# A change to a kernel

A Trainium2 kernel in raw Bass. Each change is traced through the code before it is run; then its result is given, and at the end why.

## The inputs

From the reference program:

~~~python
D_MODEL = 1024
BATCH = 1
SEQ = 512
DEPTH = 1
GRID_W = 64
CTX_LEN = 256
F_GROUPS = 4
F_GROUP_DIM = 128
F_WIDTH = F_GROUPS * F_GROUP_DIM
DN_HEADS = 8
DN_HEAD_DIM = 128
DN_WIDTH = DN_HEADS * DN_HEAD_DIM
DN_CHUNK = 64
SHORT_CONV = 5
N_DIR = 2
N_BRANCH = 2
COL_A = 0
COL_B = COL_A + N_DIR * DN_HEADS
COL_K = COL_B + N_DIR * DN_HEADS
COL_V = COL_K + DN_WIDTH
COL_Q = COL_V + DN_WIDTH
COL_Z = COL_Q + DN_WIDTH
COL_F = COL_Z + DN_WIDTH
COL_G = COL_F + F_WIDTH
IN_COLS = COL_G + N_BRANCH * D_MODEL
PEER_HEADS = 8
PEER_N_KEYS = 128
PEER_EXPERTS = PEER_N_KEYS * PEER_N_KEYS
PEER_KEY_DIM = 256
PEER_TOPK = 16
PEER_TOKEN_BLOCK = 128
N_MOD = 6
DEEPNORM_ALPHA = (2 * DEPTH) ** 0.25
DEEPNORM_BETA = (8 * DEPTH) ** -0.25
LN_EPS = 1e-6
RMS_EPS = 1e-6
L2_EPS = 1e-6
kernel_name = "hybrid_fnet_deltanet_peer_dit_layer"
_drawn_inputs = setup_inputs
def setup_inputs(seed: int = 0) -> dict:
    key = jax.random.key(seed)
    ks = jax.random.split(key, 20)
    def nrm(k, shape, s):
        return jax.random.normal(k, shape, jnp.float32) * s
    dir_shape = (DEPTH, N_DIR, DN_HEADS)
    dt = jnp.exp(jax.random.uniform(ks[9], dir_shape, jnp.float32, math.log(1e-3), math.log(1e-1)))
    return {
        'x': nrm(ks[0], (BATCH, SEQ, D_MODEL), 1.0),
        'c': nrm(ks[1], (BATCH, D_MODEL), 1.0),
        'ctx': nrm(ks[2], (BATCH, CTX_LEN, D_MODEL), 1.0),
        'c_ctx': nrm(ks[3], (D_MODEL,), 1.0),
        'w_ada': nrm(ks[4], (DEPTH, D_MODEL, N_MOD * D_MODEL), 0.5 * D_MODEL ** -0.5),
        'b_ada': nrm(ks[5], (DEPTH, N_MOD * D_MODEL), 0.02),
        'w_in': nrm(ks[6], (DEPTH, D_MODEL, IN_COLS), D_MODEL ** -0.5),
        'conv_w': nrm(ks[7], (DEPTH, SHORT_CONV, 3 * DN_WIDTH), SHORT_CONV ** -0.5),
        'a_log': jnp.log(jax.random.uniform(ks[8], dir_shape, jnp.float32, 1.0, 16.0)),
        'dt_bias': dt + jnp.log(-jnp.expm1(-dt)),
        'dn_norm_w': 1.0 + nrm(ks[10], (DEPTH, DN_HEAD_DIM), 0.02),
        'w_four': nrm(ks[11], (DEPTH, F_WIDTH, D_MODEL), F_WIDTH ** -0.5),
        'w_dn': nrm(ks[12], (DEPTH, DN_WIDTH, D_MODEL), DN_WIDTH ** -0.5),
        'w_out': nrm(ks[13], (DEPTH, D_MODEL, D_MODEL), DEEPNORM_BETA * D_MODEL ** -0.5),
        'ln_g': 1.0 + nrm(ks[14], (DEPTH, 2, D_MODEL), 0.02),
        'ln_b': nrm(ks[15], (DEPTH, 2, D_MODEL), 0.02),
        'peer_w_query': nrm(ks[16], (DEPTH, D_MODEL, PEER_HEADS * PEER_KEY_DIM), D_MODEL ** -0.5),
        'peer_sub_keys': nrm(ks[17], (DEPTH, PEER_HEADS, 2, PEER_N_KEYS, PEER_KEY_DIM // 2),
                             (PEER_KEY_DIM // 2) ** -0.5),
        'peer_u': nrm(ks[18], (DEPTH, PEER_EXPERTS, D_MODEL), D_MODEL ** -0.5),
        'peer_v': nrm(ks[19], (DEPTH, PEER_EXPERTS, D_MODEL), DEEPNORM_BETA * PEER_HEADS ** -0.5),
    }
def setup_inputs(seed=0):
    import zlib
    import numpy as np
    out = dict(_drawn_inputs(seed))
    spreads = {}
    factors = {'ctx': 8.0,
     'c_ctx': 8.0,
     'b_ada': 6.666,
     'a_log': 5.816,
     'dt_bias': 3.064,
     'dn_norm_w': 8.0}
    for name, (base, spread) in spreads.items():
        noise = np.random.default_rng([zlib.crc32(name.encode()), seed]).standard_normal(out[name].shape)
        drawn = base * np.exp(spread * noise) if base else spread * noise
        out[name] = __import__('jax').numpy.asarray(drawn.astype(out[name].dtype))
    for name, factor in factors.items():
        out[name] = (out[name] * factor).astype(out[name].dtype)
    return out
~~~

## The kernel

This version passes the check below. Parts that the changes do not touch are left out, as marked.

~~~python
import math
from contextlib import ExitStack
import numpy as np
import concourse.bass as bass
from concourse import mybir
F32 = mybir.dt.float32
F32R = mybir.dt.float32r
U32 = mybir.dt.uint32
ACT = mybir.ActivationFunctionType
ALU = mybir.AluOpType
AX = mybir.AxisListType
P = 128
D = 1024
KB = D // P
SEQ, CTX, GRID_W = 512, 256, 64
LAT = SEQ // P
CT = CTX // P
NCH = CT + LAT
H = 8
NDIR = 2
NU = NCH * NDIR
NG = NU // 4
TAPS = 5
# ... lines 24 to 29 left out
L2_EPS = 1e-6
# ... lines 31 to 35 left out
T_HEAD = 0
T_F = T_HEAD + 4 * H
T_FOUR = T_F + FG
T_MERGE = T_FOUR + 4
T_OUT = T_MERGE + 3 * KB
T_QUERY = T_OUT + KB
# ... lines 42 to 50 left out
ADA_FIRST = 2 * KB
ADA_ALL = 6 * KB
C_ID = 0
# ... lines 54 to 56 left out
C_ONE = C_LVL + LEVELS * 2 * P
# ... lines 58 to 85 left out
def bc(ap, n):
    shape = [int(s) for s in ap.shape]
    return ap.unsqueeze(len(shape)).to_broadcast([*shape, n])
# ... lines 89 to 101 left out
def layer_kernel(nc, A, dbg=None):
    stack = ExitStack()
    with stack:
# ... lines 105 to 108 left out
        bank = [stack.enter_context(nc.psum_tensor(f"bank{i}", [P, 512], F32)) for i in range(8)]
        buf = Map(nc, (nc.sbuf_base + 31) // 32 * 32, nc.sbuf_usable_end)
# ... lines 111 to 114 left out
        lat_hi = buf("lat_hi", [KB, SEQ], F32R)
        lat_lo = buf("lat_lo", [KB, SEQ], F32R)
        mods = buf("mods", [ADA_ALL, 2])
        b_ada = buf("b_ada", [ADA_ALL])
# ... lines 119 to 126 left out
        ident = cst[:, C_ID:C_ID + P]
        ones = cst[:, C_ONE:C_ONE + P]
        iota = cst[:, C_IOTA:C_IOTA + P]
        def u_dir(d):
            return cst[:, C_U + d * P:C_U + (d + 1) * P]
        def neg_dir(d):
            return cst[:, C_NEG + d * P:C_NEG + (d + 1) * P]
        after = buf.branch()
        dn = buf("dn", [H, SEQ])
        fou = buf.branch()
        ctx_hi = buf("ctx_hi", [KB, CTX], F32R)
        ctx_lo = buf("ctx_lo", [KB, CTX], F32R)
        ada = buf("ada", [2, KB * P])
        beta = buf("beta", [H * NU])
        gall = buf("gall", [H * NU])
        gcum = buf("gcum", [H * NU])
        kds = buf("kds", [H * NU])
        egl = buf("egl", [H * NU])
        cw = buf("cw", [TAPS, 3 * H])
        nrm_w = buf("nrm_w", [1])
# ... lines 147 to 153 left out
        alog = inp("alog", [16])
        expa = inp("expa", [16])
        sp = [inp(f"sp{i}", [H * NU]) for i in range(18)]
        cv = buf("cv", [2, SEQ])
# ... lines 158 to 164 stand in the diff
        rno = buf("rno", [4])
        Kn = buf("Kn", [NCH, P])
        Qn = buf("Qn", [LAT, P])
        Vt = buf("Vt", [NCH, P])
# ... lines 169 to 171 left out
        eN = buf("eN", [NU, P])
        dY = buf("dY", [NU, P])
        Lt = buf("Lt", [NU, P])
        att = buf("att", [2, NDIR, 2 * P])
        kTs = buf("kTs", [NU, P])
        qTs = buf("qTs", [2, NDIR, 2 * P])
        Kd = buf("Kd", [NU, P])
        Rd = buf("Rd", [NDIR, P])
        Vn = buf("Vn", [NDIR, P])
# ... lines 181 to 189 stand in the diff
        fourT = fou("fourT", [KB, SEQ])
        mer = fou.branch()
        fT = fou("fT", [FG, SEQ])
        fab = fou("fab", [FG, LAT, 2 * P])
        dft = fou("dft", [2, LAT, SEQ])
        low = after.branch()
        low.at += 4 * H * SEQ
# ... lines 197 to 250 left out
        split_done = sem("split_done")
        nhalf_set = sem("nhalf_set")
        cond_done = sem("cond_done")
        ada_mm = sem("ada_mm")
        mods_done = sem("mods_done")
# ... lines 256 to 269 left out
        gate_done = sem("gate_done")
        proj = sem("proj")
        conv_tap = sem("conv_tap")
        conv = sem("conv")
        silu = sem("silu")
        z_done = sem("z_done")
        sq_done = sem("sq_done")
        ssq = sem("ssq")
        rr_done = sem("rr_done")
        rn_done = sem("rn_done")
        tr = sem("tr")
        kn = sem("kn")
        trb = sem("trb")
        knt = sem("knt")
        vev = sem("vev")
        gst_done = sem("gst_done")
        gbc = sem("gbc")
        egc = sem("egc")
        dm = sem("dm")
        edm = sem("edm")
        kd_done = sem("kd_done")
# ... lines 291 to 295 left out
        nn = sem("nn")
# ... lines 297 to 304 left out
        state = sem("state")
        o_done = sem("o_done")
        sqo = sem("sqo")
# ... lines 308 to 312 left out
        rbc_done = sem("rbc_done")
        on_done = sem("on_done")
        dn_done = sem("dn_done")
# ... lines 316 to 371 left out
        def units(t):
            return t[:, :, :].rearrange("p (g d c) n -> p g d c n", g=NG, d=NDIR)
        def unit(d, chunk):
            return (chunk // 2) * 4 + d * 2 + chunk % 2
        def walk(d):
# ... lines 377 to 382 stand in the diff
            return nc.tensor.matmul(out, lo, rh, start=False, stop=stop)
        def w_block(slot, k):
            c = slice(k * P, (k + 1) * P)
            return w_hi[:, slot, c], w_lo[:, slot, c]
        block = stack.enter_context(nc.Block())
        @block.sync
        def _(sp_):
            def load_w(n, slot):
                sp_.dma_start(raw[:, slot, :], A["w"][n]).then_inc(raw_full[slot], 16)
            def load_ada(m, slot):
                sp_.dma_start(ada[:, slot, :], A["w_ada"][m]).then_inc(ada_full[slot], 16)
            sp_.dma_start(cond[:, :, :], A["cond"]).then_inc(ld_cond, 16)
            sp_.dma_start(b_ada[:, :], A["b_ada"]).then_inc(ld_cond, 16)
            load_ada(0, 0)
            load_ada(1, 1)
            for t in range(NCH):
                src = A["ctx"][t * P:(t + 1) * P, :] if t < CT else A["x"][(t - CT) * P:(t - CT + 1) * P, :]
                sp_.dma_start(xin[:, t, :], src).then_inc(ld_x[t], 16)
            sp_.dma_start(cst[:, :], A["cst"]).then_inc(ld_cst, 16)
            sp_.dma_start(ab_w[:, :, :], A["ab_w"]).then_inc(ld_ab, 16)
            sp_.dma_start(dtb[:, :], A["dtb"].partition_broadcast(P)).then_inc(ld_ab, 16)
            sp_.dma_start(alog[:, :], A["alog"].partition_broadcast(P)).then_inc(ld_ab, 16)
            sp_.dma_start(cw[:, :, :], A["cw"]).then_inc(ld_head, 16)
            sp_.dma_start(nrm_w[:, :], A["nrm_w"]).then_inc(ld_head, 16)
            load_w(0, 0)
            load_w(1, 1)
            with sp_.Fori(1, ADA_FIRST // 2) as i:
# ... lines 410 to 419 stand in the diff
                sp_.wait_ge(split_done, i + (n + 1))
                load_w(i + (n + 2), n % 2)
# ... lines 422 to 428 stand in the diff
                next_w(0, T_QUERY + j)
            with sp_.Fori(1, PH) as i:
                for j in range(4):
                    next_w(i * 4, T_QUERY + j)
# ... lines 433 to 442 left out
            def load_gl(q, slot):
                sp_.dma_start(gl[:, slot, :, :], gu_dram.rearrange("(q i) p t -> q p i t", i=4)[q]).then_inc(gl_full[slot], 16)
# ... lines 445 to 450 left out
            for j in range(2):
                sp_.wait_ge(gu_st[j], PK // 2 * 16)
# ... lines 453 to 484 left out
        def _(act):
            def hi(n, i, m, slot):
                act.wait_ge(raw_full[slot % RAW], (i * m[0] + m[1]) * 16)
                nc.scalar.copy(w_hi[:, slot, :], raw[:, slot % RAW, :]).then_inc(hi_done, 1)
            act.wait_ge(ld_cond, 32)
            nc.scalar.activation(cond_s[:, :, :], cond[:, :, :], ACT.Silu).then_inc(cond_done, 1)
            act.wait_ge(ld_ab, 48)
            nc.scalar.copy(ab_hi[:, :, :], ab_w[:, :, :]).then_inc(ab_split, 1)
            nc.scalar.activation(expa[:, :], alog[:, :], ACT.Exp).then_inc(gate_act, 1)
            act.wait_ge(mods_done, 2)
            for k in range(KB):
# ... lines 496 to 498 left out
                for s, (src, n0, n1_) in enumerate(((bank[k % 2][:, :], CTX, CTX + SEQ),
                                                    (bank[2 + k % 2][:, 0:CTX], 0, CTX))):
                    nc.scalar.activation(hm[:, k % 2, n0:n1_], src, ACT.Identity, bias=mods[:, k, s:s + 1],
                                         scale=mods[:, KB + k, s:s + 1]).then_inc(hin_mod, 1)
                act.wait_ge(hin_mod, 2 * k + 2)
                nc.scalar.copy(lat_hi[:, k, :], hm[:, k % 2, CTX:]).then_inc(hin_hi, 1)
                nc.scalar.copy(ctx_hi[:, k, :], hm[:, k % 2, 0:CTX]).then_inc(hin_hi, 1)
            for j in range(RING):
                hi(j, 0, (0, j // 2 + 1), j)
            act.wait_ge(gate_step, 5)
            nc.scalar.activation(sp[3][:, :], sp[2][:, :], ACT.Exp).then_inc(gate_act, 1)
            nc.scalar.activation(sp[4][:, :], sp[1][:, :], ACT.Exp, scale=-1.0).then_inc(gate_act, 1)
            act.wait_ge(gate_done, 4)
# ... lines 512 to 518 stand in the diff
                    nc.scalar.activation(dst[:, a:b], cv[:, o % 2, 0:b - a], ACT.Silu).then_inc(silu, 1)
# ... lines 520 to 553 stand in the diff
            act.wait_ge(dn_done, H)
            act.dma_start(dft[:, :, :, :], A["dft"]).then_inc(ld_dft, 16)
            for m in range(FG):
                act.wait_ge(f_mm, m + 1)
                nc.scalar.copy(fT[:, m, :], bank[m % 2][:, :]).then_inc(f_ev, 1)
                hi_n(T_F + RING + m)
            for m in range(FG):
                act.wait_ge(fy_mm, m + 1)
                nc.scalar.copy(fy_hi[:, m, :], bank[6 + m % 2][:, :]).then_inc(fy_h, 1)
            for m in range(H):
                nc.scalar.copy(dn_hi[:, m, :], dn[:, m, :]).then_inc(dnh, 1)
            for m in range(KB):
                act.wait_ge(four_mm, m + 1)
                nc.scalar.copy(fourT[:, m, :], bank[m % 2][:, :]).then_inc(four_ev, 1)
                if m % 2:
                    hi_n(T_FOUR + RING + m // 2)
            act.wait_ge(dnl, H)
            act.dma_start(x1[:, :, :], A["x"].rearrange("(b p) n -> p b n", p=P)).then_inc(ld_res, 16)
            with act.Fori(0, 2) as i:
                for m in range(4):
# ... lines 574 to 579 left out
                    nc.scalar.copy(mg_hi[:, bass.ds(i * 4 + m, 1), :], ma[:, 2:3, :]).then_inc(mgh, 1)
# ... lines 581 to 584 left out
            for m in range(KB):
                act.wait_ge(out_mm, m + 1)
                nc.scalar.activation(yT[:, m, :], bank[m % 2][:, :], ACT.Copy,
                                     scale=mods[:, 2 * KB + m, 0:1]).then_inc(yt_done, 1)
                hi_n(T_OUT + RING + m)
            for k in range(KB):
# ... lines 591 to 593 left out
                nc.scalar.activation(h2[:, k % 2, :], bank[k % 2][:, :], ACT.Identity, bias=mods[:, 3 * KB + k, 0:1],
                                     scale=mods[:, 4 * KB + k, 0:1]).then_inc(h2_mod, 1)
# ... lines 596 to 642 left out
            def act_c(i, y):
                act.wait_ge(cf_done, i + (y + 1))
                nc.scalar.copy(c_hi[:, y % 4, :], cf[:, y % 2, :]).then_inc(ch, 1)
# ... lines 646 to 657 left out
            for k in range(KB):
                nc.scalar.activation(acc[:, k, :], bank[k][:, :], ACT.Copy, scale=mods[:, 5 * KB + k, 0:1]).then_inc(fin, 1)
        @block.gpsimd
        def _(pool):
            def lo(slot, *count):
                pool.wait_ge(hi_done, *count)
                nc.gpsimd.tensor_sub(w_lo[:, slot, :], raw[:, slot % RAW, :],
                                     w_hi[:, slot, :].bitcast(F32)).then_inc(split_done, 1)
            nc.gpsimd.memset(nhalf[:, :], -0.5).then_inc(nhalf_set, 1)
            pool.wait_ge(nhalf_set, 1)
            pool.wait_ge(ln_var, 1)
# ... lines 669 to 689 stand in the diff
                k4 = kTs[:, :, :].rearrange("p (g d c) n -> p g d (c n)", g=NG, d=NDIR)
                for d in range(NDIR):
                    nc.gpsimd.tensor_mul(k4[:, :, d, :], knT[:, :].rearrange("p (g n) -> p g n", g=NG),
                                         e4[:, :, d, :]).then_inc(kts, 1)
                pool.wait_ge(knt, h * 3 + 3)
# ... lines 695 to 704 stand in the diff
            for n_norm in (1, 2):
                pool.wait_ge(ln_var, n_norm + 1)
                nc.gpsimd.tensor_tensor(rstd[:, 0:LAT], vare[:, 0:LAT], nhalf[:, 0:LAT], ALU.pow).then_inc(ln_rstd, 1)
            with pool.Fori(0, (T_ALL - T_QUERY - RING) // 4) as i:
                for j in range(4):
                    lo(j, i * 4 + (T_QUERY + RING + 1 + j))
# ... lines 711 to 713 left out
        def _(dve):
# ... lines 715 to 727 left out
            nc.vector.tensor_scalar(vare[:, :], mv[:, :, 1], LN_EPS, None, ALU.add).then_inc(ln_var, 1)
# ... lines 729 to 775 left out
            for d in range(NDIR):
                nc.vector.tensor_tensor(gv(gall)[:, d], gv(sp[14])[:, d], over_units(expa, d),
                                        ALU.mult).then_inc(gate_done, 1)
            link(nc.vector.tensor_scalar(sp[15][:, :], sp[4][:, :], 1.0, None, ALU.add))
            nc.vector.reciprocal(beta[:, :], sp[15][:, :]).then_inc(gate_done, 1)
            dve.wait_ge(cum_mm, 3)
            link(nc.vector.tensor_copy(gcum[:, :], bank[5][:, 0:H * NU]))
            nc.vector.tensor_tensor(sp[17][:, :], bank[5][:, H * NU:2 * H * NU], gcum[:, :],
                                    ALU.subtract).then_inc(gate_done, 1)
# ... lines 785 to 824 stand in the diff
                    dve.wait_ge(egc, h * 3 + (g + 1))
                    for q in range(4):
                        u = 4 * g + q
                        nc.vector.scalar_tensor_tensor(dY[:, u, :], bank[5 + g][:, q * P:(q + 1) * P],
                                                       gcum[:, bass.ds(h * NU + u, 1)], neg_dir(q // 2),
                                                       ALU.subtract, ALU.min).then_inc(dm, 1)
                dve.wait_ge(kk, h * 2 + 1)
                for g in range(NG):
                    dve.wait_ge(edm, h * 3 + (g + 1))
                    for q in range(4):
                        u, c = 4 * g + q, 2 * g + q % 2
                        nc.vector.scalar_tensor_tensor(Lt[:, u, :], bank[2 + c // 4][:, (c % 4) * P:(c % 4 + 1) * P],
                                                       beta[:, bass.ds(h * NU + u, 1)], dY[:, u, :],
                                                       ALU.mult, ALU.mult).then_inc(lt, 1)
                dve.wait_ge(kk, h * 2 + 2)
                d4 = dY[:, :, :].rearrange("p (g d c) n -> p g d (c n)", g=NG, d=NDIR)
# ... lines 841 to 846 stand in the diff
                        m = cst[:, bass.ds(lv * (2 * P) + C_LVL, 2 * P)].rearrange("p (d n) -> p d n", d=NDIR)
                        m = m.unsqueeze(2).to_broadcast([P, NDIR, 2, P])
                        nc.vector.tensor_tensor(units(eN)[:, g], bank[2 + g][:, :].rearrange(
                            "p (d c n) -> p d c n", d=NDIR, c=2), m, ALU.mult).then_inc(nn, 1)
                dve.wait_ge(kts, h * 4 + 4)
                masked(h, 0, h * 21)
                id4 = rep(ident, 4)
                for g in range(NG):
                    u4 = slice(4 * g, 4 * g + 4)
                    dve.wait_ge(nn, h * 21 + (g + 1))
                    nc.vector.tensor_tensor(dY[:, u4, :], eN[:, u4, :], id4, ALU.add).then_inc(y_done, 1)
                    dve.wait_ge(xy, h * 21 + (g + 1))
                    nc.vector.tensor_tensor(gX[:, u4, :], bank[5 + g][:, :].rearrange(b4, b=P), id4,
                                            ALU.add).then_inc(x_done, 1)
                def add_up(base, last):
                    for g in range(NG):
                        u4 = slice(4 * g, 4 * g + 4)
                        dve.wait_ge(xy, base + (g + 1))
                        if not last:
                            nc.vector.tensor_tensor(dY[:, u4, :], dY[:, u4, :], bank[2 + g][:, :].rearrange(b4, b=P),
                                                    ALU.add).then_inc(y_done, 1)
                        nc.vector.tensor_tensor(gX[:, u4, :], gX[:, u4, :], bank[5 + g][:, :].rearrange(b4, b=P),
                                                ALU.add).then_inc(x_done, 1)
# ... lines 870 to 874 left out
                for s in range(NCH):
# ... lines 876 to 880 left out
                    for d in range(NDIR):
                        u = unit(d, walk(d)[s])
                        dve.wait_ge(solve, h * 12 + (2 * s + d + 1))
                        nc.vector.tensor_scalar(Vn[:, d, :], bank[5 + d][:, 0:P], beta[:, bass.ds(h * NU + u, 1)],
                                                None, ALU.mult).then_inc(vn, 1)
                    if s < NCH - 1:
                        for d in range(NDIR):
# ... lines 888 to 890 left out
                            if s == 0:
                                nc.vector.tensor_copy(St[:, d, 0, :], new).then_inc(state, 1)
                            else:
                                dve.wait_ge(state, h * 10 + (2 * (s - 1) + d + 1))
# ... lines 895 to 909 stand in the diff
                dve.wait_ge(fab_mm, e + 1)
                nc.vector.tensor_copy(fab[:, e // 2, 2 * (e % 2):2 * (e % 2) + 2, :].rearrange("p a b -> p (a b)"),
                                      bank[2 + e % 4][:, :]).then_inc(fab_ev, 1)
            for m in range(FG):
                dve.wait_ge(fy_h, m + 1)
                nc.vector.tensor_sub(fy_lo[:, m, :], bank[6 + m % 2][:, :], fy_hi[:, m, :].bitcast(F32)).then_inc(fy_l, 1)
            for m in range(H):
                dve.wait_ge(dnh, m + 1)
                nc.vector.tensor_sub(dn_lo[:, m, :], dn[:, m, :], dn_hi[:, m, :].bitcast(F32)).then_inc(dnl, 1)
            dve.wait_ge(four_ev, KB)
            with dve.Fori(0, 2) as i:
                for m in range(4):
                    dve.wait_ge(sig, i * 8 + (2 * m + 1))
                    nc.vector.tensor_tensor(ma[:, 0, :], sg[:, 0, :], fourT[:, bass.ds(i * 4 + m, 1), :].rearrange("p o n -> p (o n)"),
                                            ALU.mult).then_inc(mer_v, 1)
                    dve.wait_ge(sig, i * 8 + (2 * m + 2))
                    dve.wait_ge(mer_mm, i * 12 + (3 * m + 3))
                    nc.vector.tensor_tensor(ma[:, 1, :], sg[:, 1, :], bank[3 * (m % 2) + 2][:, :],
                                            ALU.mult).then_inc(mer_v, 1)
                    dve.wait_ge(mer_v, i * 12 + (3 * m + 2))
                    nc.vector.tensor_tensor(ma[:, 2, :], ma[:, 0, :], ma[:, 1, :], ALU.add).then_inc(mer_v, 1)
                    dve.wait_ge(mgh, i * 4 + (m + 1))
                    nc.vector.tensor_tensor(mg_lo[:, bass.ds(i * 4 + m, 1), :], ma[:, 2:3, :],
                                            mg_hi[:, bass.ds(i * 4 + m, 1), :].bitcast(F32), ALU.subtract).then_inc(mgl, 1)
# ... lines 934 to 1092 left out
        def _(pe):
            mm, transpose = nc.tensor.matmul, nc.tensor.transpose
            def ada_tile(slot, out):
                for k in range(KB):
                    last = mm(out, ada[:, slot, k * P:(k + 1) * P], cond_s[:, k, :], start=k == 0, stop=k == KB - 1)
                last.then_inc(ada_mm, 1)
# ... lines 1099 to 1105 left out
            for k in range(KB):
                if k >= 2:
                    pe.wait_ge(hin_mod, 2 * (k - 1))
                for t in range(NCH):
                    dst = bank[2 + k % 2][:, t * P:(t + 1) * P] if t < CT else bank[k % 2][:, (t - CT) * P:(t - CT + 1) * P]
# ... lines 1111 to 1114 left out
            for t in range(NCH):
                xh, xl, c = (ctx_hi, ctx_lo, t) if t < CT else (lat_hi, lat_lo, t - CT)
                for k in range(KB):
                    last = mm3(bank[4][:, t * 32:(t + 1) * 32], xh[:, k, c * P:(c + 1) * P], xl[:, k, c * P:(c + 1) * P],
                               ab_hi[:, k, :], ab_lo[:, k, :], k == 0, k == KB - 1)
            last.then_inc(ab_mm, 1)
            pe.wait_ge(gate_done, 2)
            for d in range(NDIR):
                v = gall[:, :].rearrange("p (a d c) -> p d a c", d=NDIR, c=2)[:, d]
                o = bank[5][:, 0:H * NU].rearrange("p (a d c) -> p d a c", d=NDIR, c=2)[:, d]
# ... lines 1125 to 1171 stand in the diff
                    last = mm(bank[2 + c // 4][:, (c % 4) * P:(c % 4 + 1) * P], kc, kc, start=True, stop=True)
                last.then_inc(kk, 1)
                for c in range(LAT):
# ... lines 1175 to 1186 stand in the diff
                        last = transpose(bank[5 + g][:, q * P:(q + 1) * P], eN[:, 4 * g + q, :], ident)
                    last.then_inc(xy, 1)
                def level(done, last_level):
                    for g in range(NG):
# ... lines 1191 to 1209 left out
                pe.wait_ge(kd_done, h * 2 + 2)
                first = True
                for s in range(NCH):
                    lat = s >= CT
                    for d in range(NDIR):
# ... lines 1215 to 1217 left out
                        pe.wait_ge(state, h * 10 + (2 * (s - 1) + d + 1))
                        mm(bank[3 + d][:, 0:P], kTs[:, unit(d, c), :], St[:, d, (s - 1) % 2, :], start=True,
                           stop=True).then_inc(ks, 1)
                        if lat:
                            mm(bank[2][:, (c - CT) * P:(c - CT + 1) * P], St[:, d, (s - 1) % 2, :],
# ... lines 1223 to 1234 stand in the diff
                        if s < NCH - 1:
                            mm(bank[3 + d][:, 0:P], Kd[:, unit(d, c), :], Vn[:, d, :], start=True,
                               stop=True).then_inc(kdv, 1)
                        if lat:
                            end = s == NCH - 1 and d == 1
                            last = mm(bank[2][:, (c - CT) * P:(c - CT + 1) * P], Vn[:, d, :],
                                      att[:, (c - CT) // 2, d, (c % 2) * P:(c % 2 + 1) * P], start=False, stop=end,
# ... lines 1242 to 1255 stand in the diff
                    pe.wait_ge(dn_done, H)
                if m >= 2:
                    pe.wait_ge(f_ev, m - 1)
                for k in range(KB):
                    last = mm3(bank[m % 2][:, :], *w_block(m, k), lat_hi[:, k, :], lat_lo[:, k, :], k == 0, k == KB - 1)
# ... lines 1261 to 1293 left out
            with pe.Fori(0, 2) as i:
                for m in range(4):
                    for t in range(3):
# ... lines 1297 to 1300 left out
                        xh, xl = (lat_hi, lat_lo) if t < 2 else (dn_hi, dn_lo)
# ... lines 1302 to 1456 left out
~~~

## The check

Each version is built for the chip and then run in the instruction-level simulator with its race detector on. The run must end, and the outputs must be finite and agree with the reference within bounds. A version can fail by a data race, a semaphore race, a deadlock, NaN or inf, wrong values, a read of memory that it has not written, or a refusal by the build. The simulator fills memory that was never written with NaN and refuses most reads of bytes that still belong to an earlier tile.

## Change 1, to the kernel above

~~~diff
--- before.py
+++ after.py
@@ -158,7 +158,6 @@
         kT = buf("kT", [NCH * P])
         vT = buf("vT", [NCH * P])
         qT = buf("qT", [SEQ])
-        szT = buf("szT", [SEQ])
         rr = buf("rr", [2, 16])
         rn = buf("rn", [16])
         ro = buf("ro", [4])
@@ -181,9 +180,9 @@
         St = buf("St", [NDIR, 2, P])
         gst = gX
         sqv = Lt[:, :, :].rearrange("p a b -> p (a b)")
-        rst = kT[:, 0:LAT * P].rearrange("p (a b) -> p a b", a=LAT)
-        rbc = qT
-        onT = vT[:, 0:SEQ]
+        rst = kTs[:, 0:LAT, :]
+        rbc = kTs[:, LAT:2 * LAT, :].rearrange("p a b -> p (a b)")
+        onT = kTs[:, 2 * LAT:3 * LAT, :].rearrange("p a b -> p (a b)")
         fy_hi = ctx_hi[:, :, :].rearrange("p a b -> p (a b)").rearrange("p (a b) -> p a b", a=FG)
         fy_lo = ctx_lo[:, :, :].rearrange("p a b -> p (a b)").rearrange("p (a b) -> p a b", a=FG)
         fou.at += 4 * 2 * KB * CTX
@@ -377,6 +376,7 @@
             return [*range(NCH)] if d == 0 else [*range(CT - 1, -1, -1), *range(NCH - 1, CT - 1, -1)]
         def per_head(t, h):
             return t[:, bass.ds(h * NU, NU)]
+        P_BANK = (0, 7, 1, 0, 7, 1)
         def mm3(out, hi, lo, rh, rl, start, stop):
             nc.tensor.matmul(out, hi, rh, start=start, stop=False)
             nc.tensor.matmul(out, hi, rl, start=False, stop=False)
@@ -410,10 +410,13 @@
                 for j in range(2):
                     sp_.wait_ge(ada_mm, i * 2 + (j - 1))
                     load_ada(i * 2 + j, j)
+            for j in range(4):
+                sp_.wait_ge(split_done, j + 1)
+                load_w(j + 2, j % 2)
             with sp_.Fori(0, H) as h:
                 for j in range(4):
-                    sp_.wait_ge(split_done, h * 4 + (j + 1))
-                    load_w(h * 4 + (j + 2), j % 2)
+                    sp_.wait_ge(split_done, h * 4 + (j + 5))
+                    load_w(h * 4 + (j + 6), j % 2)
                     sp_.wait_ge(ada_mm, h * 4 + (ADA_FIRST + j - 1))
                     load_ada(h * 4 + (ADA_FIRST + j), j % 2)
             def next_w(i, n):
@@ -422,7 +425,7 @@
             def store_gu(i, x):
                 sp_.wait_ge(gelu, i + (x + 1))
                 sp_.dma_start(gu_dram[i + x], gu[:, x % 2, :]).then_inc(gu_st[x % 2], 16)
-            with sp_.Fori(0, (T_QUERY - T_F) // 2) as i:
+            with sp_.Fori(2, (T_QUERY - T_F) // 2) as i:
                 for j in range(2):
                     next_w(i * 2, T_F + j)
             for j in range(4):
@@ -512,7 +515,7 @@
             nc.scalar.activation(kds[:, :], sp[17][:, :], ACT.Exp).then_inc(gate_act, 1)
             act.wait_ge(cum_mm, 3)
             nc.scalar.activation(egl[:, :], bank[5][:, H * NU:2 * H * NU], ACT.Exp).then_inc(gate_act, 1)
-            with act.Fori(0, H) as h:
+            def activations(h):
                 for o, (dst, a, b) in enumerate(((kT, CTX, CTX + SEQ), (kT, 0, CTX),
                                                  (vT, CTX, CTX + SEQ), (vT, 0, CTX), (qT, 0, SEQ))):
                     act.wait_ge(conv, h * 5 + (o + 1))
@@ -520,34 +523,43 @@
                     if o in (1, 3, 4):
                         j = o // 2
                         hi(None, h, (2, 3 + j // 2), j)
-                act.wait_ge(dn_done, h)
                 act.wait_ge(proj, h * 6 + 6)
-                nc.scalar.activation(szT[:, :], bank[1][:, :], ACT.Silu).then_inc(z_done, 1)
                 hi(None, h, (2, 4), 3)
-                act.wait_ge(silu, h * 5 + 2)
+                nc.scalar.activation(dn[:, bass.ds(h, 1), :].rearrange("p o n -> p (o n)"), bank[1][:, :], ACT.Silu).then_inc(z_done, 1)
+                act.wait_ge(silu, h * 5 + 5)
                 nc.scalar.activation(sqv[:, 0:NCH * P], kT[:, :], ACT.Square).then_inc(sq_done, 1)
-                act.wait_ge(silu, h * 5 + 5)
                 nc.scalar.activation(sqv[:, NCH * P:NCH * P + SEQ], qT[:, :], ACT.Square).then_inc(sq_done, 1)
-                act.wait_ge(tr, h * 3 + 3)
-                nc.scalar.copy(Vt[:, 0:4, :].rearrange("p a b -> p (a b)"), bank[5][:, :]).then_inc(vev, 1)
-                nc.scalar.copy(Vt[:, 4:6, :].rearrange("p a b -> p (a b)"), bank[6][:, 0:CTX]).then_inc(vev, 1)
+            def exp_decay(h):
+                for g in range(NG):
+                    act.wait_ge(gbc, h * 3 + (g + 1))
+                    nc.scalar.activation(eN[:, 4 * g:4 * g + 4, :].rearrange("p a b -> p (a b)"), bank[5 + g][:, :],
+                                         ACT.Exp).then_inc(egc, 1)
+            def act_head(h, more):
                 act.wait_ge(trb, h * 2 + 1)
                 nc.scalar.copy(knT[:, 0:512], bank[2][:, :]).then_inc(knt, 1)
                 nc.scalar.copy(knT[:, 512:], bank[3][:, 0:CTX]).then_inc(knt, 1)
                 act.wait_ge(trb, h * 2 + 2)
                 nc.scalar.copy(qnT[:, :], bank[4][:, :]).then_inc(knt, 1)
                 for g in range(NG):
-                    act.wait_ge(gbc, h * 3 + (g + 1))
-                    nc.scalar.activation(eN[:, 4 * g:4 * g + 4, :].rearrange("p a b -> p (a b)"), bank[5 + g][:, :],
-                                         ACT.Exp).then_inc(egc, 1)
-                for g in range(NG):
                     act.wait_ge(dm, h * 12 + 4 * (g + 1))
                     v = dY[:, 4 * g:4 * g + 4, :].rearrange("p a b -> p (a b)")
                     nc.scalar.activation(v, v, ACT.Exp).then_inc(edm, 1)
+                act.wait_ge(tr, h * 3 + 3)
+                nc.scalar.copy(Vt[:, 0:4, :].rearrange("p a b -> p (a b)"), bank[5][:, :]).then_inc(vev, 1)
+                nc.scalar.copy(Vt[:, 4:6, :].rearrange("p a b -> p (a b)"), bank[6][:, 0:CTX]).then_inc(vev, 1)
+                if more:
+                    activations(h + 1)
                 act.wait_ge(o_done, h + 1)
-                nc.scalar.activation(sqv[:, 0:SEQ], bank[2][:, :], ACT.Square).then_inc(sqo, 1)
+                nc.scalar.activation(cv[:, 1, :], bank[2][:, :], ACT.Square).then_inc(sqo, 1)
+                if more:
+                    exp_decay(h + 1)
                 act.wait_ge(rbc_mm, h + 1)
-                nc.scalar.copy(rbc[:, :], bank[4][:, :]).then_inc(rbc_done, 1)
+                nc.scalar.copy(rbc, bank[4][:, :]).then_inc(rbc_done, 1)
+            activations(0)
+            exp_decay(0)
+            with act.Fori(0, H - 1) as h:
+                act_head(h, True)
+            act_head(H - 1, False)
             def hi_n(q, i=0, per=0):
                 act.wait_ge(raw_full[q % RAW], i * (per // 2 * 16) + (q // 2 + 1) * 16)
                 nc.scalar.copy(w_hi[:, q % RING, :], raw[:, q % RAW, :]).then_inc(hi_done, 1)
@@ -669,21 +681,15 @@
             nc.gpsimd.tensor_tensor(rstd[:, :], vare[:, :], nhalf[:, 0:NCH], ALU.pow).then_inc(ln_rstd, 1)
             for j in range(RING):
                 lo(j, j + 1)
-            with pool.Fori(0, H) as h:
-                for j in range(4):
-                    lo(j, h * 4 + (5 + j))
+            for j in range(4):
+                lo(j, 5 + j)
+            def inverse_norms(h):
                 pool.wait_ge(rr_done, h * 2 + 2)
                 nc.gpsimd.tensor_tensor(rn[:, 0:NCH + LAT], rr[:, 0, 0:NCH + LAT], nhalf[:, 0:NCH + LAT],
                                         ALU.pow).then_inc(rn_done, 1)
+            inverse_norms(0)
+            def pool_head(h, more):
                 pool.wait_ge(dn_done, h)
-                pool.wait_ge(gate_done, 5)
-                nc.gpsimd.tensor_copy(gst[:, :, :], bc(per_head(gall, h), P)).then_inc(gst_done, 1)
-                pool.wait_ge(kn, h * 3 + 2)
-                for d in range(NDIR):
-                    scale = per_head(kds, h).rearrange("p (g d c) -> p g d c", g=NG, d=NDIR)[:, :, d, :]
-                    nc.gpsimd.tensor_mul(units(Kd)[:, :, d, :, :],
-                                         Kn[:, :, :].rearrange("p (g c) n -> p g c n", g=NG),
-                                         bc(scale, P)).then_inc(kd_done, 1)
                 pool.wait_ge(knt, h * 3 + 2)
                 pool.wait_ge(egc, h * 3 + 3)
                 e4 = eN[:, :, :].rearrange("p (g d c) n -> p g d (c n)", g=NG, d=NDIR)
@@ -695,10 +701,27 @@
                 for d in range(NDIR):
                     nc.gpsimd.tensor_mul(qTs[:, :, d, :], qnT[:, :].rearrange("p (g n) -> p g n", g=2),
                                          e4[:, 1:NG, d, :]).then_inc(kts, 1)
+                pool.wait_ge(kn, h * 3 + 2)
+                for d in range(NDIR):
+                    scale = per_head(kds, h).rearrange("p (g d c) -> p g d c", g=NG, d=NDIR)[:, :, d, :]
+                    nc.gpsimd.tensor_mul(units(Kd)[:, :, d, :, :],
+                                         Kn[:, :, :].rearrange("p (g c) n -> p g c n", g=NG),
+                                         bc(scale, P)).then_inc(kd_done, 1)
+                if more:
+                    for j in range(2):
+                        lo(j, h * 4 + (9 + j))
                 pool.wait_ge(ro_done, h + 1)
                 nc.gpsimd.tensor_tensor(rno[:, :], ro[:, :], nhalf[:, 0:LAT], ALU.pow).then_inc(rno_done, 1)
+                if more:
+                    inverse_norms(h + 1)
                 pool.wait_ge(rno_done, h + 1)
                 nc.gpsimd.tensor_mul(rst, bc(rno[:, :], P), rep(ones, LAT)).then_inc(rst_done, 1)
+                if more:
+                    for j in range(2, 4):
+                        lo(j, h * 4 + (9 + j))
+            with pool.Fori(0, H - 1) as h:
+                pool_head(h, True)
+            pool_head(H - 1, False)
             with pool.Fori(0, (T_QUERY - T_F) // 4) as i:
                 for j in range(4):
                     lo(j, i * 4 + (T_F + RING + 1 + j))
@@ -785,40 +808,41 @@
             dve.wait_ge(gate_act, 5)
             dve.wait_ge(ld_head, 32)
             nc.vector.tensor_copy(sp[16][:, :], beta[:, :]).then_inc(gate_done, 1)
-            with dve.Fori(0, H) as h:
-                for o in range(5):
-                    kind, lat = o // 2, o % 2 == 0
-                    n_row, row = (SEQ // GRID_W, GRID_W) if lat else (1, CTX)
-                    src = bank[o % 2][:, 0:n_row * row].rearrange("p (r n) -> p r n", r=n_row)
-                    dst = cv[:, o % 2, 0:n_row * row].rearrange("p (r n) -> p r n", r=n_row)
-                    dve.wait_ge(silu, h * 5 + max(o - 1, 0))
-                    dve.wait_ge(proj, h * 6 + (o + 1))
-                    def tap(t):
-                        return cw[:, t, bass.ds(h + kind * H, 1)]
-                    nc.vector.tensor_scalar(dst, src, tap(TAPS // 2), None, ALU.mult).then_inc(conv_tap, 1)
-                    others = [t for t in range(TAPS) if t != TAPS // 2]
-                    for n, t in enumerate(others):
-                        s = t - TAPS // 2
-                        a, b = max(0, -s), row - max(0, s)
-                        dve.wait_ge(conv_tap, h * 20 + (4 * o + n + 1))
-                        nc.vector.scalar_tensor_tensor(dst[:, :, a:b], src[:, :, a + s:b + s], tap(t), dst[:, :, a:b],
-                                                       ALU.mult, ALU.add).then_inc(conv if n == 3 else conv_tap, 1)
-                dve.wait_ge(ada_mm, h * 4 + (ADA_FIRST + 4))
-                nc.vector.tensor_tensor(mods[:, bass.ds(h * 4 + ADA_FIRST, 4), :],
-                                        bank[7][:, 256:264].rearrange("p (a b) -> p a b", b=2),
-                                        bc(b_ada[:, bass.ds(h * 4 + ADA_FIRST, 4)], 2), ALU.add).then_inc(mods_done, 1)
+            def convolution(h, o):
+                kind, lat = o // 2, o % 2 == 0
+                n_row, row = (SEQ // GRID_W, GRID_W) if lat else (1, CTX)
+                src = bank[P_BANK[o]][:, 0:n_row * row].rearrange("p (r n) -> p r n", r=n_row)
+                dst = cv[:, o % 2, 0:n_row * row].rearrange("p (r n) -> p r n", r=n_row)
+                dve.wait_ge(silu, h * 5 + max(o - 1, 0))
+                dve.wait_ge(proj, h * 6 + (o + 1))
+                def tap(t):
+                    return cw[:, t, bass.ds(h + kind * H, 1)]
+                nc.vector.tensor_scalar(dst, src, tap(TAPS // 2), None, ALU.mult).then_inc(conv_tap, 1)
+                others = [t for t in range(TAPS) if t != TAPS // 2]
+                for n, t in enumerate(others):
+                    s = t - TAPS // 2
+                    a, b = max(0, -s), row - max(0, s)
+                    dve.wait_ge(conv_tap, h * 20 + (4 * o + n + 1))
+                    nc.vector.scalar_tensor_tensor(dst[:, :, a:b], src[:, :, a + s:b + s], tap(t), dst[:, :, a:b],
+                                                   ALU.mult, ALU.add).then_inc(conv if n == 3 else conv_tap, 1)
+            def decays(h):
+                nc.vector.tensor_copy(gst[:, :, :], bc(per_head(gall, h), P)).then_inc(gst_done, 1)
+            def square_norms(h):
                 dve.wait_ge(ssq, h + 1)
-                nc.vector.tensor_scalar(rr[:, 0, 0:NCH], bank[7][:, 0:NCH], L2_EPS, None, ALU.add).then_inc(rr_done, 1)
-                nc.vector.tensor_scalar(rr[:, 0, NCH:NCH + LAT], bank[7][:, NCH:NCH + LAT], float(P), P * L2_EPS,
-                                        ALU.mult, ALU.add).then_inc(rr_done, 1)
-                dve.wait_ge(tr, h * 3 + 2)
+                nc.vector.tensor_scalar(rr[:, 0, 0:NCH], bank[3][:, LAT:LAT + NCH], L2_EPS, None,
+                                        ALU.add).then_inc(rr_done, 1)
+                nc.vector.tensor_scalar(rr[:, 0, NCH:NCH + LAT], bank[3][:, LAT + NCH:LAT + NCH + LAT], float(P),
+                                        P * L2_EPS, ALU.mult, ALU.add).then_inc(rr_done, 1)
+            def dve_head(h, more):
+                dve.wait_ge(tr, h * 3 + 1)
                 dve.wait_ge(kd_done, h * 2)
                 dve.wait_ge(rn_done, h + 1)
                 b4 = "p (a b) -> p a b"
-                nc.vector.tensor_tensor(Kn[:, 0:4, :], bank[2][:, :].rearrange(b4, b=P), bc(rn[:, 0:4], P),
+                nc.vector.tensor_tensor(Kn[:, 0:4, :], bank[0][:, :].rearrange(b4, b=P), bc(rn[:, 0:4], P),
                                         ALU.mult).then_inc(kn, 1)
-                nc.vector.tensor_tensor(Kn[:, 4:6, :], bank[3][:, 0:CTX].rearrange(b4, b=P), bc(rn[:, 4:6], P),
+                nc.vector.tensor_tensor(Kn[:, 4:6, :], bank[1][:, 0:CTX].rearrange(b4, b=P), bc(rn[:, 4:6], P),
                                         ALU.mult).then_inc(kn, 1)
+                dve.wait_ge(tr, h * 3 + 2)
                 nc.vector.tensor_tensor(Qn[:, :, :], bank[4][:, :].rearrange(b4, b=P), bc(rn[:, 6:10], P),
                                         ALU.mult).then_inc(kn, 1)
                 for g in range(NG):
@@ -841,6 +865,10 @@
                 for g in range(2):
                     nc.vector.tensor_tensor(att[:, g, :, :], rep(bank[4][:, g * 256:(g + 1) * 256], NDIR),
                                             d4[:, g + 1, :, :], ALU.mult).then_inc(att_done, 1)
+                dve.wait_ge(ada_mm, h * 4 + (ADA_FIRST + 4))
+                nc.vector.tensor_tensor(mods[:, bass.ds(h * 4 + ADA_FIRST, 4), :],
+                                        bank[0][:, 0:8].rearrange("p (a b) -> p a b", b=2),
+                                        bc(b_ada[:, bass.ds(h * 4 + ADA_FIRST, 4)], 2), ALU.add).then_inc(mods_done, 1)
                 def masked(h, lv, base):
                     for g in range(NG):
                         dve.wait_ge(n1, base + (g + 1))
@@ -895,15 +923,30 @@
                                 nc.vector.scalar_tensor_tensor(St[:, d, s % 2, :], St[:, d, (s - 1) % 2, :],
                                                                egl[:, bass.ds(h * NU + u, 1)], new,
                                                                ALU.mult, ALU.add).then_inc(state, 1)
+                    if more and s:
+                        convolution(h + 1, s - 1)
+                if more:
+                    decays(h + 1)
                 dve.wait_ge(ssqo, h + 1)
+                if more:
+                    dve.wait_ge(ssq, h + 2)
                 nc.vector.tensor_scalar(ro[:, :], bank[3][:, 0:LAT], 1.0 / P, RMS_EPS, ALU.mult,
                                         ALU.add).then_inc(ro_done, 1)
+                if more:
+                    square_norms(h + 1)
                 dve.wait_ge(rbc_done, h + 1)
-                nc.vector.tensor_tensor(onT, bank[2][:, :], rbc[:, :], ALU.mult).then_inc(on_done, 1)
+                nc.vector.tensor_tensor(onT, bank[2][:, :], rbc, ALU.mult).then_inc(on_done, 1)
                 dve.wait_ge(z_done, h + 1)
                 dve.wait_ge(on_done, h + 1)
-                nc.vector.scalar_tensor_tensor(dn[:, h, :], onT, nrm_w[:, 0:1], szT[:, :], ALU.mult,
-                                               ALU.mult).then_inc(dn_done, 1)
+                o_h = dn[:, bass.ds(h, 1), :].rearrange("p o n -> p (o n)")
+                nc.vector.scalar_tensor_tensor(o_h, onT, nrm_w[:, 0:1], o_h, ALU.mult, ALU.mult).then_inc(dn_done, 1)
+            for o in range(5):
+                convolution(0, o)
+            decays(0)
+            square_norms(0)
+            with dve.Fori(0, H - 1) as h:
+                dve_head(h, True)
+            dve_head(H - 1, False)
             nc.vector.tensor_scalar(mods[:, 4 * KB:5 * KB, :], mods[:, 4 * KB:5 * KB, :], 1.0, None,
                                     ALU.add).then_inc(mods_done, 1)
             for e in range(2 * FG):
@@ -1125,47 +1168,59 @@
                 mm(o, u_dir(d), v, start=True, stop=True).then_inc(cum_mm, 1)
             mm(bank[5][:, H * NU:2 * H * NU], ones, gall[:, :], start=True, stop=True).then_inc(cum_mm, 1)
             pe.wait_ge(gate_done, 5)
-            with pe.Fori(0, H) as h:
-                o = 0
-                for j in range(4):
-                    pe.wait_ge(split_done, h * 4 + (j + 1))
-                    for lat in ((True, False) if j < 2 else (True,)):
-                        if o == 1:
+            def project(h, o, blocks):
+                j = (0, 0, 1, 1, 2, 3)[o]
+                xh, xl, n = (ctx_hi, ctx_lo, CTX) if o in (1, 3) else (lat_hi, lat_lo, SEQ)
+                for k in blocks:
+                    if k == 0:
+                        pe.wait_ge(split_done, h * 4 + (j + 1))
+                        if o == 0:
+                            pe.wait_ge(mods_done, h + 2)
+                        elif o == 2:
                             pe.wait_ge(z_done, h)
                         else:
-                            pe.wait_ge(conv, h * 5 + max(o - 1, 0))
-                        xh, xl, n = (lat_hi, lat_lo, SEQ) if lat else (ctx_hi, ctx_lo, CTX)
-                        for k in range(KB):
-                            last = mm3(bank[o % 2][:, 0:n], *w_block(j, k), xh[:, k, :], xl[:, k, :],
-                                       k == 0, k == KB - 1)
+                            pe.wait_ge(conv, h * 5 + max(o - 2, 0))
+                    last = mm3(bank[P_BANK[o]][:, 0:n], *w_block(j, k), xh[:, k, :], xl[:, k, :], k == 0, k == KB - 1)
+                    if k == KB - 1:
                         last.then_inc(proj, 1)
-                        o += 1
-                pe.wait_ge(state, h * 10)
-                for j in range(4):
+            def by_token(src, n, banks):
+                for c in range(n):
+                    last = transpose(bank[banks[c // 4]][:, (c % 4) * P:(c % 4 + 1) * P], src[:, c * P:(c + 1) * P], ident)
+                last.then_inc(tr, 1)
+            def squares(h):
+                pe.wait_ge(sq_done, h * 2 + 2)
+                for c in range(NCH + LAT):
+                    last = mm(bank[3][:, LAT + c:LAT + c + 1], sqv[:, c * P:(c + 1) * P], ones[:, 0:1],
+                              start=True, stop=True)
+                last.then_inc(ssq, 1)
+            def start_head(h):
+                pe.wait_ge(gst_done, h + 1)
+                pe.wait_ge(conv, h * 5 + 5)
+                for g in range(NG):
+                    for q in range(4):
+                        last = mm(bank[5 + g][:, q * P:(q + 1) * P], gst[:, 4 * g + q, :], u_dir(q // 2), start=True, stop=True)
+                    last.then_inc(gbc, 1)
+                pe.wait_ge(silu, h * 5 + 5)
+                pe.wait_ge(z_done, h + 1)
+                by_token(kT, NCH, (0, 1))
+            def pe_head(h, more):
+                def ada_next(j):
                     pe.wait_ge(ada_full[j % 2], h * 32 + (8 + j // 2 + 1) * 16)
-                    ada_tile(j % 2, bank[7][:, 256 + 2 * j:258 + 2 * j])
-                pe.wait_ge(dn_done, h)
-                for src, n, b0, count in ((kT, NCH, 2, 2), (qT, LAT, 4, 5), (vT, NCH, 5, 4)):
-                    pe.wait_ge(silu, h * 5 + count)
-                    for c in range(n):
-                        last = transpose(bank[b0 + c // 4][:, (c % 4) * P:(c % 4 + 1) * P], src[:, c * P:(c + 1) * P], ident)
-                    last.then_inc(tr, 1)
-                pe.wait_ge(sq_done, h * 2 + 2)
-                pe.wait_ge(mods_done, h + 3)
-                for c in range(NCH + LAT):
-                    last = mm(bank[7][:, c:c + 1], sqv[:, c * P:(c + 1) * P], ones[:, 0:1], start=True, stop=True)
-                last.then_inc(ssq, 1)
-                for src, n, b0, count in ((Kn, NCH, 2, 2), (Qn, LAT, 4, 3)):
+                    ada_tile(j % 2, bank[0][:, 2 * j:2 * j + 2])
+                def by_channel(src, n, b0, count):
                     pe.wait_ge(kn, h * 3 + count)
                     for c in range(n):
                         last = transpose(bank[b0 + c // 4][:, (c % 4) * P:(c % 4 + 1) * P], src[:, c, :], ident)
                     last.then_inc(trb, 1)
-                pe.wait_ge(gst_done, h + 1)
-                pe.wait_ge(vev, h * 2 + 2)
-                for g in range(NG):
-                    for q in range(4):
-                        last = mm(bank[5 + g][:, q * P:(q + 1) * P], gst[:, 4 * g + q, :], u_dir(q // 2), start=True, stop=True)
-                    last.then_inc(gbc, 1)
+                pe.wait_ge(dn_done, h)
+                by_token(qT, LAT, (4,))
+                by_channel(Kn, NCH, 2, 2)
+                ada_next(0)
+                by_channel(Qn, LAT, 4, 3)
+                ada_next(1)
+                pe.wait_ge(dm, h * 12 + 12)
+                by_token(vT, NCH, (5, 6))
+                ada_next(2)
                 pe.wait_ge(knt, h * 3 + 3)
                 for c in range(NCH):
                     kc = knT[:, c * P:(c + 1) * P]
@@ -1175,12 +1230,14 @@
                     last = mm(bank[4][:, c * P:(c + 1) * P], knT[:, (c + CT) * P:(c + CT + 1) * P],
                               qnT[:, c * P:(c + 1) * P], start=True, stop=True)
                 last.then_inc(kk, 1)
+                ada_next(3)
                 pe.wait_ge(lt, h * 12 + 12)
                 pe.wait_ge(att_done, h * 2 + 2)
                 for g in range(NG):
                     for q in range(4):
                         last = transpose(bank[2 + g][:, q * P:(q + 1) * P], Lt[:, 4 * g + q, :], ident)
                     last.then_inc(n1, 1)
+                pe.wait_ge(vev, h * 2 + 2)
                 for g in range(NG):
                     pe.wait_ge(nn, h * 21 + (g + 1))
                     for q in range(4):
@@ -1223,12 +1280,16 @@
                                qTs[:, (c - CT) // 2, d, (c % 2) * P:(c % 2 + 1) * P], start=first, stop=False,
                                skip_group_check=True)
                             first = False
+                    if more:
+                        project(h + 1, s, range(0, 3))
                     for d in range(NDIR):
                         c = walk(d)[s]
                         if s:
                             pe.wait_ge(res, h * 10 + (2 * (s - 1) + d + 1))
                         rhs = Rd[:, d, :] if s else Vt[:, c, :]
                         mm(bank[5 + d][:, 0:P], gX[:, unit(d, c), :], rhs, start=True, stop=True).then_inc(solve, 1)
+                    if more:
+                        project(h + 1, s, range(3, 5))
                     for d in range(NDIR):
                         c = walk(d)[s]
                         pe.wait_ge(vn, h * 12 + (2 * s + d + 1))
@@ -1242,14 +1303,26 @@
                                       skip_group_check=True)
                             if end:
                                 last.then_inc(o_done, 1)
+                    if more:
+                        project(h + 1, s, range(5, KB))
                 pe.wait_ge(sqo, h + 1)
                 for c in range(LAT):
-                    last = mm(bank[3][:, c:c + 1], sqv[:, c * P:(c + 1) * P], ones[:, 0:1], start=True, stop=True)
+                    last = mm(bank[3][:, c:c + 1], cv[:, 1, c * P:(c + 1) * P], ones[:, 0:1], start=True, stop=True)
                 last.then_inc(ssqo, 1)
+                if more:
+                    squares(h + 1)
+                    start_head(h + 1)
                 pe.wait_ge(rst_done, h + 1)
                 for c in range(LAT):
                     last = mm(bank[4][:, c * P:(c + 1) * P], rst[:, c, :], ident, start=True, stop=True)
                 last.then_inc(rbc_mm, 1)
+            for o in range(6):
+                project(0, o, range(KB))
+            squares(0)
+            start_head(0)
+            with pe.Fori(0, H - 1) as h:
+                pe_head(h, True)
+            pe_head(H - 1, False)
             for m in range(FG):
                 pe.wait_ge(split_done, T_F + m + 1)
                 if m == 0:
~~~

### Trace

1. Inventory, in diff order.
   - `szT` goes. `rst`, `rbc` and `onT` move into `kTs` thirds (4 of 12 units each). `P_BANK = (0, 7, 1, 0, 7, 1)` is new.
   - Sync peels four weight loads, shifts its loop by 4, and starts the F loop at 2.
   - ACT is split into `activations`, `exp_decay` and `act_head`. z goes into `dn`; the output squares go into `cv[:, 1]`.
   - Pool: `gst` moves to DVE, `Kd` follows `kts`, and the `lo` calls run one head ahead.
   - DVE: `convolution(h + 1, s - 1)` sits inside the scan. Norms move to bank 3 columns 4:14, the k tokens are read from banks 0 and 1, and ada from bank 0.
   - PE: `project(h + 1, s, ...)` sits inside the scan, then `squares`, `start_head`, and `ada_next` in bank 0.

2. Weight tile counts. Peeled loads bring tiles 2..5. Loop h, j waits `split_done` 4h+5+j and loads 4h+6+j, so the last is 37. The F loop at i=2 waits `split_done` 37 by `next_w` (`i + (n + 1)`, load `i + (n + 2)`), and loads 38. No tile is skipped or repeated, and slot parity holds.

3. Can sync, ACT and Pool lock over weights? Head 0:
   - `activations(0)` needs tiles 4..7. Tile 6 needs split 5. Tile 7 needs split 6, after `ada_mm` 15, which the first 16 ada tiles give.
   - Tile 8 needs split 7. Tile 9 needs split 8 and `ada_mm` 17, from `ada_next(0)`.
   - `activations(1)` needs tiles 8..11. Tile 10 needs split 9 and `ada_mm` 18. Tile 11 needs split 10 and `ada_mm` 19.
   - Splits 9 and 10 are Pool's `lo(0, 9)` and `lo(1, 10)`, placed before `ro_done`. Ada 17..19 are issued before the scan, so the chain advances.
   - In head 6, `activations(7)` reads tiles 32..35 and Pool reaches `hi_done` 36. Sync's h=7, j=3 waits split 36. Closed.

4. Ada tiles: in head 1, tile 23 needs split 12 (Pool's last `lo` of head 0) and `ada_mm` 22 from `ada_next(1)`. The last is 7·4+16+3 = 47. DVE waits `ada_mm` 4h+20 after `kk` 2, and PE issues `ada_next(3)` before waiting on anything DVE does later.

5. Does ada in bank 0 collide with DVE's `Kn` read? `ada_next(0)` follows `by_channel(Kn...)`, which waits `kn` 3h+2, after both `Kn` reads. `project(h + 1, 0)` waits `mods_done` (h+1)+2 = h+3, exactly the count after head h's update of a semaphore standing at 2. Closed.

6. Projection banks:
   - o=3 in bank 0 waits `conv` 5h'+1, the o=0 reader. o=4 in bank 7 waits +2. o=5 in bank 1 waits +3.
   - o=2 in bank 1 waits `z_done` h', the previous z reader.
   - o=1 in bank 7 has only `conv` 5h', so is DVE's last `gX` read of bank 7 ordered? At s=1 PE first waits `state` 10h+1, which DVE issues after every `x_done` operation. That orders it.
   - The scan itself holds banks 2, 3, 4, 5 and 6, disjoint from 0, 1 and 7. A zero region is one bank by the Trainium skill's PSUM page, so a projection's start cannot clear bank 2's open group.

7. Scan cycle. `convolution(h+1, 0)` runs at the end of DVE s=1 and needs proj 1, finished at the end of PE s=0. At s=5, `convolution(.., 4)` needs `silu` +3 and proj 5 (PE s=4). PE's o=5 at s=5 needs `conv` +3, issued at DVE s=3. ACT enters `activations(h+1)` after `vev`, before `o_done`, so it can supply these silus.

8. `cv[:, 1]`. ACT writes the output squares after its own o=3 silu read. PE reads them for `ssqo`. The next o=1 convolution comes after DVE waited `ssqo`. It is not overwritten in between, since o=4 uses half 0. Closed.

9. Bank 3. `ssqo` uses columns 0:4, then `squares(h+1)` uses 4:14 of the same bank. Could DVE read during those writes, a collision on the PSUM page? DVE waits `ssqo` and then `ssq` h+2 before reading either. PE's later work is in banks 5-7, 0-1 and 4; its next bank 3 write follows `dn_done`. The single-shot starts clear bits only, so columns 0:4 keep their data. ACT's squares precede its `o_done` wait, so `sq_done` arrives.

10. `start_head(h+1)`. Banks 5 and 6 were read for `Vn`, and PE waited the last `vn`. Bank 7 needs o=4's readers: `conv` 5. Bank 0 was o=3's and bank 1 was z's: `conv` and `z_done` cover them. For head 0, ACT's bank 5 `egl` read precedes `silu` 3 on its FIFO, and `conv` 5 requires that. `gst` is `gX`: DVE writes after receiving all 12 `solve` increments, and PE waits `gst_done`.

11. Following reads of those banks. The v transposes in banks 5 and 6 wait `dm` 12h+12, and `dm` follows `egc`. `vev` is now waited before bank 5 is transposed into again. `by_token(qT)` in bank 4 waits `dn_done` h, which follows ACT's `rbc` copy. The `tr` counts are k +1, q +2, v +3, matching the new waits. ACT overwrites vT and qT only after next-head convolutions, which follow those transposes on PE.

12. Aliases in `kTs`. PE's last read is `ks` at s=5. Pool writes `rst` after `ro_done`, ACT writes `rbc` after `rbc_mm`, and DVE writes `onT` after `rbc_done`. Pool's next `kTs` write waits `dn_done`. The thirds end at unit 12 = NU, with disjoint ranges.

13. z in `dn`: ACT writes slice h+1 while DVE later updates slice h, so they are disjoint. The in-place product waits `z_done` and `on_done`. `sqv` is `Lt`: PE's reads of `Lt` in head h precede proj 6, and DVE's next `Lt` write follows `ssq`.

14. Pool's removed `gate_done` 5 guarded `kds` and `gall`. `gall` is now read by DVE after `gate_act` 5, and ACT had waited `gate_done` 4. `kds` is read after `kn`, issued by DVE after that same wait. `rn` for h+1 is written after `ro_done`, past the `Qn` read. `rr` is rewritten after DVE's `rn_done` wait.

15. `szT` removal shifts overlays down 2 KiB. The first writers (convolutions, silus, `decays`) stand behind `gate_act` 5 or projections. The exact overlay lines are omitted. `b4` is now local to `dve_head`; every printed use is inside it.

16. Forecast: no fault followed. The riskiest new access is the bank 3 sharing of `ssqo` and `squares`, closed by `dve.wait_ge(ssq, h + 2)`. Next is bank 7 at s=1, closed by the `state` wait. Doubt remains for omitted lines, so a pass is expected.

Verdict before the run: it passes the check (chance of passing: 84 in 100).

### Result

The version passed the check.

## Why change 1 passed

A near version failed with a data race:

~~~text
PsumBankConflict: PSUM bank conflict (core 0): PE WRITE(bank5) and the earlier Activation READ(bank5) both use PSUM bank 5, partitions 0-31, and nothing orders them: the earlier instruction is Activation instruction #65 and engine PE is only synchronized with Activation instructions through #64.
Prior Instruction I-800 : ACT TensorCopy wait:S[tr]>=R[Activation_tmp_797] out=[dt.float32@Vt_112_set:[[768, 128], [1, 512]]] in=[dt.float32@bank5_set:[[512, 128], [1, 512]]]  update:S[vev]++1
[cut]
~~~

From that version to this one:

~~~diff
--- before.py
+++ after.py
@@ -1238,4 +1238,5 @@
                         last = transpose(bank[2 + g][:, q * P:(q + 1) * P], Lt[:, 4 * g + q, :], ident)
                     last.then_inc(n1, 1)
+                pe.wait_ge(vev, h * 2 + 2)
                 for g in range(NG):
                     pe.wait_ge(nn, h * 21 + (g + 1))
~~~

The easiest place to break was the reuse of bank 5 after the v transposes. PE writes v tokens into banks 5 and 6 with `by_token(vT, NCH, (5, 6))`. ACT copies them to `Vt` only after its three `edm` exponentials. PE then writes bank 5 again with `transpose(bank[5 + g]..., eN[:, 4 * g + q, :], ident)`. Of PE's other waits there, `knt` comes from ACT copies issued before these two, `lt`, `att_done` and `nn` come from DVE, and through `edm` DVE knows only the ACT work issued before the copies. `pe.wait_ge(vev, h * 2 + 2)` is what orders both copies before that write.

The near version differs by that line alone. Its message names the ACT read of bank 5 with 512 columns into `Vt`, which is the first `vev` copy, instruction #65, and says PE knows ACT only through #64, likely the last `edm` exponential. The PE instruction is not named; it is likely the g = 0 transpose into bank 5. The old wait stood before the `gbc` matmuls, and the change removed it there because those matmuls now run in `start_head`.

The rule comes from the message and agrees with the Trainium skill's PSUM page: two engines on one bank and quadrant need an order, and an overlap on the chip raises a collision.

The trace in hindsight. The forecast was right. Step 11 decided it with "`vev` is now waited before bank 5 is transposed into again", though it closed the point in one clause and did not show that `lt` and `nn` leave the copies uncovered. Step 16 ranked bank 3 and bank 7 as riskier; the near version's run points at bank 5. Step 15 rested on left-out overlay lines. The pass settles that doubt for the simulator.

To carry over. When an evacuating copy on one engine is moved later in a head, and the wait on it is removed from its old place, find the next write to the same PSUM bank and check that some wait in front of it covers that copy itself, not only earlier work of the copying engine.
